# A change to a kernel

A Trainium2 kernel in raw Bass. Each change is traced through the code before it is run; then its result is given, and at the end why.

## The inputs

From the reference program:

~~~python
D_MODEL = 1024
BATCH = 1
SEQ = 256
DEPTH = 1
DEC_BATCH = 1
DEC_SEQ = 2048
PAST_LEN = 128
GRID_W = 64
EPS = 1e-6
N_HEADS = 8
N_KV_HEADS = 2
HEAD_DIM = 64
D_ATTN = N_HEADS * HEAD_DIM
D_KV = N_KV_HEADS * HEAD_DIM
Q_BLOCK = 128
ROPE_THETA = 10000.0
SSM_HEADS = 8
SSM_HEAD_DIM = 64
D_SSM = SSM_HEADS * SSM_HEAD_DIM
SSM_STATE = 64
SSM_GROUPS = 2
CONV_K = 5
CHUNK = 128
D_XBC = D_SSM + 2 * SSM_GROUPS * SSM_STATE
D_MIX = D_ATTN + D_SSM
D_IN_PROJ = D_ATTN + 2 * D_KV + D_SSM + D_XBC + 2 * SSM_HEADS
N_EGROUPS = 4
EXPERTS_PER_GROUP = 8
N_EXPERTS = N_EGROUPS * EXPERTS_PER_GROUP
TOP_K = 2
D_EXPERT = 512
MOE_BLOCK = 128
N_MOD = 6
kernel_name = "hymba_axial_gqa_bissd_hmoe_encoder"
~~~

The reference program's inputs, by name, type and shape:

~~~text
x_prompt: float32 [1, 256, 1024]
x_sample: float32 [1, 2048, 1024]
c_prompt: float32 [1, 1024]
c_sample: float32 [1, 1024]
w_ada: float32 [1, 1024, 6144]
b_ada: float32 [1, 6144]
norm1_g: float32 [1, 1024]
w_in: float32 [1, 1024, 2064]
q_norm_g: float32 [1, 64]
k_norm_g: float32 [1, 64]
attn_out_g: float32 [1, 512]
conv_w: float32 [1, 5, 1, 768]
conv_b: float32 [1, 768]
a_log: float32 [1, 2, 8]
dt_bias: float32 [1, 2, 8]
d_skip: float32 [1, 8]
ssm_norm_g: float32 [1, 512]
w_out: float32 [1, 1024, 1024]
norm2_g: float32 [1, 1024]
w_rg: float32 [1, 1024, 4]
b_rg: float32 [1, 4]
w_re: float32 [1, 4, 1024, 8]
b_re: float32 [1, 4, 8]
w1: float32 [1, 32, 1024, 512]
w3: float32 [1, 32, 1024, 512]
w2: float32 [1, 32, 512, 1024]
final_g: float32 [1024]
~~~

## The kernel

This version passes the check below. Parts that the changes do not touch are left out, as marked.

~~~python
import itertools
import math
from contextlib import ExitStack
import numpy as np
import concourse.bass as bass
from concourse import mybir
F32 = mybir.dt.float32
I32 = mybir.dt.int32
F32R = mybir.dt.float32r
ALU = mybir.AluOpType
ACT = mybir.ActivationFunctionType
AX = mybir.AxisListType
P = 128
D = 1024
KC = D // P
S_PROMPT, S_SAMPLE = 256, 2048
T = S_PROMPT + S_SAMPLE
NT = T // P
NT0 = S_PROMPT // P
ST = 256
NST = T // ST
HD = 64
NH, NKV = 8, 2
# ... lines 24 to 37 left out
NG, EG = 4, 8
NE = NG * EG
# ... lines 40 to 42 left out
MOD_FIRST, MOD_LAST, MOD_PART = 2 * D, 5 * D, 512
MOD_SIDE = 3
# ... lines 45 to 48 left out
def wait_alone(eng, sem, value, passed):
    if isinstance(value, int):
        wait(eng, sem, value)
    else:
        eng.wait_ge(sem, value)
        eng.sem_inc(passed, 1)
class Tally:
    def __init__(self, eng, sem):
        self.eng, self.sem, self.base, self.n = eng, sem, 0, 0
# ... lines 58 to 60 left out
    def link(self, instruction):
        self.done(instruction)
        self.eng.wait_ge(self.sem, self.base + self.n)
    def here(self):
        return self.base + self.n
    def at(self, base):
        self.base, self.n = base, 0
def rows_of(vector, n, length, offset=0):
    return bass.AP(tensor=vector.tensor, offset=offset, ap=[[0, n], [1, length]])
def mod_cols(start, j):
    return slice(start + j * MOD_PART, start + (j + 1) * MOD_PART)
def side_rows(j):
    return slice(j % MOD_SIDE * 32, j % MOD_SIDE * 32 + 2)
def setup_phase(nc, I, S, R):
    ctx = ExitStack()
    with ctx:
        def sb(name, shape, dt=F32):
            return ctx.enter_context(nc.sbuf_tensor(name, shape, dt))
        def sem(name):
            return ctx.enter_context(nc.semaphore(name))
        NV = 16 + 8 + 8 + TAPS * XC + XC + 4 + 4
        HALF, SIDES = MOD_PART // 2, 2
# ... lines 83 to 85 left out
        NJ = MOD_FIRST // MOD_PART
        wada = sb("w_ada_tiles", [P, 3, KC, MOD_PART])
        mod = sb("b_ada_and_mod", [P, NJ, HALF])
# ... lines 89 to 96 left out
        mod_ready, mod_done, mod_turned = sem("mod_ready"), sem("mod_done"), sem("mod_turned")
# ... lines 98 to 104 left out
        def _(sp):
            at = 0
            for src in ("c_prompt", "c_sample", "norm1_g", "norm2_g", "conv_w", "conv_b", "attn_out_g", "ssm_norm_g"):
# ... lines 108 to 112 left out
                sp.dma_start(rows[at:at + n, :], flat.rearrange("(r p) -> r p", p=P)).then_inc(rows_in, 16)
# ... lines 114 to 117 left out
            def load_ada(j):
                if j >= 3:
                    sp.wait_ge(mod_ready, j - 2)
                sp.dma_start(wada[:, j % 3], wv[:, :, mod_cols(0, j)]).then_inc(w_in_sem[j % 3], 16)
            load_ada(0)
            for h in range(SIDES):
                src = bass.AP(tensor=I["b_ada"].tensor, offset=h * HALF, ap=[[0, 2], [MOD_PART, NJ], [1, HALF]])
                sp.dma_start(mod[side(h), :, :], src).then_inc(bada_in, 16)
# ... lines 126 to 133 left out
            sp.dma_start(S["w_ada_ahead"][:, :, :], wv[:, 0:KC // 2, mod_cols(MOD_FIRST, 0)]).then_inc(S["ada_ahead_in"], 16)
# ... lines 135 to 140 left out
        def _(pe):
            def turn_x(j):
                pe.wait_ge(S["xhat_ready"], j + 1)
                for k in range(KC):
                    last = nc.tensor.transpose(ps_x[:, j, k, :], xhat[:, j, k * P:(k + 1) * P], S["ident"][:, :])
                last.then_inc(S["x_turned"], 1)
            def modulate(j):
                pe.wait_ge(w_in_sem[j % 3], 16 * (j // 3 + 1))
                wait(pe, mod_done, SIDES * (j - 1))
# ... lines 150 to 153 left out
                last.then_inc(mod_ready, 1)
            def turn_mod(j):
                pe.wait_ge(mod_done, SIDES * (j + 1))
# ... lines 157 to 184 left out
        def _(dve):
# ... lines 186 to 193 left out
            for j in range(NJ):
                dve.wait_ge(mod_ready, j + 1)
                for h in range(SIDES):
                    nc.vector.tensor_tensor(mod[side(h), j, :], ps_m[side(h), j % 2, 0:HALF], mod[side(h), j, :], ALU.add).then_inc(mod_done, 1)
            dve.wait_ge(mod_turned, NJ)
# ... lines 199 to 218 left out
def input_phase(nc, I, S, R):
    ctx = ExitStack()
    with ctx:
        def sb(name, shape, dt=F32):
            return ctx.enter_context(nc.sbuf_tensor(name, shape, dt))
        def sem(name):
            return ctx.enter_context(nc.semaphore(name))
# ... lines 226 to 243 left out
        consts_in, pool_zero = sem("consts_in"), sem("pool_zero")
# ... lines 245 to 258 left out
        def _(sp):
            def load_x(s):
                for j in range(2):
                    wait_alone(sp, xhat_ready, s * 2 - 1 + j, S["passed"])
                    sp.dma_start(x[:, j, :], I["x_sample"][0, bass.ds((s - 1) * ST + j * P, P), :]).then_inc(x_in[j], 16)
            sp.dma_start(rope[:, :, :, :], I["const_rope"]).then_inc(consts_in, 16)
            for h0, n, name in ((0, NH, "q_norm_g"), (NH, NKV, "k_norm_g")):
                src = bass.AP(tensor=I[name].tensor, offset=0, ap=[[0, P], [0, n], [1, HD]])
                sp.dma_start(gain[:, h0:h0 + n, :], src).then_inc(consts_in, 16)
            for s, p, g in steps(sp):
# ... lines 269 to 271 left out
                for j in range(2):
                    rows = bass.ds(s * ST + j * P, P)
                    wait_alone(sp, z_staged, s * 2 + j + 1, S["passed"])
                    sp.dma_start(R["z"][rows, :], zs[:, j, :]).then_inc(z_out[j], 16)
                    wait_alone(sp, q_staged, s * 2 + j + 1, S["passed"])
                    sp.dma_start(R["qT"][:, :, rows], qTs[:, :, :]).then_inc(q_out, 16)
                wait_alone(sp, conv_ready, s + 2, S["passed"])
                col = (s - 1) * ST + (CONV_BASE[1] - 2) if g else CONV_BASE[0] - 2
                sp.dma_start(conv_rows[:, :, bass.ds(col, ST)], conv[:, :, :]).then_inc(conv_stored, 16)
# ... lines 281 to 285 left out
            sp.wait_ge(conv_stored, 16 * NST)
            sp.wait_ge(q_out, 16 * NT)
            for j in range(2):
                sp.wait_ge(z_out[j], 16 * NST)
# ... lines 290 to 341 left out
        def _(pe):
            w = S["w_in"]
            def turn_x(s, j):
                pe.wait_ge(xhat_ready, s * 2 + j + 1)
                wait(pe, n1_ready, s * 2 + j)
                for k in range(KC):
                    last = nc.tensor.transpose(ps_x[:, k, :], xhat[:, j, k * P:(k + 1) * P], S["ident"][:, :])
                last.then_inc(x_turned, 1)
            def project(p, j, r, parts):
                at = 0
                for c0, n in parts:
                    for k in range(KC):
                        last = nc.tensor.matmul(ps_o[:, r, at:at + n], n1T[:, p, k, j * P:(j + 1) * P], w[:, k, c0:c0 + n],
                                                start=(k == 0), stop=(k == KC - 1))
                    at += n
# ... lines 357 to 364 left out
            def turn_qk(s, j):
                wait_alone(pe, qr_ready, s * 2 + j + 1, S["passed"])
                wait_alone(pe, q_staged, s * 2 + j, S["passed"])
# ... lines 368 to 370 left out
                wait_alone(pe, k_kept, s * 2 + j, S["passed"])
# ... lines 372 to 374 left out
            def weights(s, n):
                if isinstance(s, int) and s == 0:
                    pe.wait_ge(S["w_in_loaded"][n], 16 * len(W_IN_PARTS[n]))
            for s, p, g in steps(pe):
# ... lines 379 to 388 left out
                    wait(pe, z_staged, s * 2 + 1) if j else wait(pe, raw_ready, s * 3)
                    weights(s, 2)
                    project(p, j, 2, W_IN_PARTS[2])
                weights(s, 3)
# ... lines 393 to 402 stand in the diff
        @block.vector
        def _(dve):
            own = Tally(dve, dve_own)
            split = Tally(dve, kq_own)
# ... lines 407 to 413 left out
            def heads(s, g, j):
# ... lines 415 to 429 left out
                for part, half, fn in zip(parts, (0, 1, 1, 0), (0, 1, 0, 1)):
                    table = rope[:, bass.ds(t, 1), fn, :].rearrange("p o (a d) -> p o a d", a=2).to_broadcast([P, NQK, 2, HD // 4])
                    last = nc.vector.tensor_tensor(part, halves[:, :, :, half, :], table, ALU.mult)
                own.link(last)
                nc.vector.tensor_tensor(out[:, :, :, 0, :], parts[0], parts[1], ALU.subtract)
                nc.vector.tensor_tensor(out[:, :, :, 1, :], parts[2], parts[3], ALU.add).then_inc(qr_ready, 1)
            def keep_qk(s, j):
# ... lines 437 to 439 left out
                nc.vector.tensor_tensor(qTs[HD:P, :, :].bitcast(F32R), ps_q[0:HD, :, :], qTs[0:HD, :, :], ALU.subtract).then_inc(q_staged, 1)
                dve.wait_ge(k_turned, s * 2 + j + 1)
                cols = bass.ds(s * ST + j * P, P)
                nc.vector.tensor_scalar(S["kT1"][0:HD, :, cols], ps_k[0:HD, 0:NKV, :], 1.0, None, ALU.mult)
                split.link(nc.vector.tensor_scalar(S["kT2"][0:HD, :, cols], ps_k[0:HD, 0:NKV, :], 1.0, None, ALU.mult))
                nc.vector.tensor_tensor(S["kT2"][HD:P, :, cols], ps_k[0:HD, 0:NKV, :], S["kT2"][0:HD, :, cols].bitcast(F32),
                                        ALU.subtract).then_inc(k_kept, 1)
# ... lines 447 to 459 left out
            dve.wait_ge(consts_in, 48)
# ... lines 461 to 495 left out
def attention_phase(nc, I, S, R, g):
# ... lines 497 to 504 left out
    HALF = KT // 2
    NS = NKV * HALF
    SLOTS = 8 if g else 4
    NJ = 0 if g else (MOD_LAST - MOD_FIRST) // MOD_PART
# ... lines 509 to 513 left out
    with ctx:
        def sb(name, shape, dt=F32):
            return ctx.enter_context(nc.sbuf_tensor(f"{name}_{g}", shape, dt))
        def sem(name):
            return ctx.enter_context(nc.semaphore(f"{name}_{g}"))
        qm = sb("q_for_max", [P, 2, NH, P], F32R)
        qh = sb("q_rounded_twice", [P, 2, NH, P], F32R)
        ql = sb("q_rest_and_max", [HD + NH, 2, NH, P], F32R)
        mx = sb("part_max", [P, 2, NH, H])
        nm = sb("neg_max", [P, 2, NH])
        pf = sb("probs", [P, SLOTS, 2 * W])
        acc = sb("prob_sums", [P, 2 * W]) if HALF > 1 else None
# ... lines 526 to 534 stand in the diff
        fold = sb("fold_halves", [P, HD])
        ones = sb("two_ones", [P, 2])
        ob = sb("attn_rows", [P, 2, NH, HD])
        ps_m = ctx.enter_context(nc.psum_tensor(f"ps_max_{g}", [P, 2, 512], F32))
        ps_s = ctx.enter_context(nc.psum_tensor(f"ps_scores_{g}", [P, 2, 1024], F32))
# ... lines 540 to 547 left out
        def is_last(t):
            return isinstance(t, int) and t == NQ - 1
        def load_scan(sp):
            for name in ("dt_bias", "a_log", "d_skip"):
                sp.dma_start(S[name][:, :], rows_of(I[name], P, S[name].shape[1])).then_inc(S["ssm_smalls"], 16)
            sp.dma_start(S["masks"][:, :, :], I["const_masks"]).then_inc(S["ssm_smalls"], 16)
            rows = R["conv"].rearrange("(c p) t -> p c t", p=P)
# ... lines 555 to 559 left out
        def late(t, p, step, delay):
            back = -((step - delay) // NS) if step < delay else 0
            n = step - delay + back * NS
            if n >= NS or (isinstance(t, int) and t - back < 0):
# ... lines 564 to 570 left out
        def _(sp):
            def load(dst, t, hi, done):
                rows = slice(0, HD) if hi else slice(HD, P)
                sp.dma_start(dst.bitcast(F32), R["qT"][rows, :, bass.ds((t + first) * P, P)]).then_inc(done, 16)
            def load_for_max(t, p):
                for r in (slice(0, HD), slice(HD, P)):
                    load(qm[r, p, :, :], t, True, qm_in[p])
            def load_q(t, p):
                for r in (slice(0, HD), slice(HD, P)):
                    load(qh[r, p, :, :], t, True, q_in[p])
                load(ql[0:HD, p, :, :], t, False, q_in[p])
# ... lines 582 to 596 stand in the diff
                    wait_alone(sp, m_scores, (t + 1) * NM, S["passed"])
                    load_for_max(t + 2, p)
                if not (isinstance(t, int) and t == 0):
                    wait_alone(sp, o_taken, t * NKV, S["passed"])
                    sp.dma_start(R["mix"][bass.ds((t + first - 1) * P, P), 0:NH * HD],
                                 ob[:, 1 - p, :, :].rearrange("p h d -> p (h d)")).then_inc(stored[1 - p], 16)
            sp.wait_ge(o_taken, NQ * NKV)
# ... lines 604 to 614 stand in the diff
            def maximum(t, p, n):
                h, part = divmod(n, H)
                if n == 0:
                    pe.wait_ge(qm_in[p], (t - p) * 16 + 32)
# ... lines 619 to 655 left out
            def follow(t, p, step):
                if at := late(t, p, step, D_PV):
                    weigh(*at)
                if (at := late(t, p, step, D_TURN)) and last_of_group(at[2]):
                    turn(at[0], at[2] // HALF)
# ... lines 661 to 676 left out
            for n in range(NJ // MOD_SIDE):
                pe.wait_ge(ada_in[n], 16 * MOD_SIDE)
# ... lines 679 to 681 left out
                for k in range(KC):
                    for j in range(n * MOD_SIDE, (n + 1) * MOD_SIDE):
                        at = j * KC + k - KC // 2
                        w = wada[:, at, :] if at >= 0 else S["w_ada_ahead"][:, k, :]
                        last = nc.tensor.matmul(ps_s[side_rows(j), n, 0:MOD_PART], S["csilu"][:, k, :], w, start=(k == 0), stop=(k == KC - 1))
                last.then_inc(mod_ready, 1)
        @block.scalar
        def _(act):
# ... lines 690 to 696 left out
            def follow(t, p, step):
                if (at := late(t, p, step, D_OT)) and last_of_group(at[2]):
                    kv = at[2] // HALF
                    act.wait_ge(pv_done, at[0] * NS + at[2] + 1)
                    wait(act, o_turned, (at[0] - 1) * NKV + kv + 1)
# ... lines 702 to 709 left out
        def _(dve):
# ... lines 711 to 722 left out
            def add(t, p, n):
                kv, group, at = n // HALF, t * NKV + n // HALF, n % HALF
                whole = acc[:, :] if HALF > 1 else pf[:, slot(p, n), :]
                if HALF == 1 or at > 0:
                    dve.wait_ge(exp_done, t * NS + n + 1)
                if at == 1:
                    wait(dve, acc_ready, group)
                    nc.vector.tensor_tensor(acc[:, :], pf[:, slot(p, n - 1), :], pf[:, slot(p, n), :], ALU.add).then_inc(acc_done, 2)
                elif at > 1:
                    dve.wait_ge(acc_done, t * NS + n)
                    nc.vector.tensor_tensor(acc[:, :], acc[:, :], pf[:, slot(p, n), :], ALU.add).then_inc(acc_done, 1)
                if at == HALF - 1:
# ... lines 735 to 746 left out
            def follow(t, p, step):
                if at := late(t, p, step, D_ADD):
                    add(*at)
                if (at := late(t, p, step, D_OUT)) and last_of_group(at[2]):
                    take(at[0], at[1], at[2] // HALF)
# ... lines 752 to 755 left out
            for t, p in query_tiles(dve, NQ):
                for n in range(NS):
                    if not is_last(t):
# ... lines 759 to 761 left out
                    if n == ROW_STEP and not is_last(t):
                        spread_max(t + 1, 1 - p)
            for step in AFTER_LAST:
                follow(NQ - 1, 1, step)
            for j in range(NJ):
# ... lines 767 to 773 stand in the diff
def ssm_phase(nc, I, S, R):
    ctx = ExitStack()
    H, N2, W = SSM_H, 2 * SSM_H, D_SSM
    GW = W // SSM_G
    HG = SSM_H // SSM_G
    ACS, EA, DT, DTDE, CD, NACS = range(6)
    with ctx:
        def sb(name, shape, dt=F32):
            return ctx.enter_context(nc.sbuf_tensor(name, shape, dt))
        def sem(name):
            return ctx.enter_context(nc.semaphore(name))
# ... lines 785 to 815 left out
        def _(gp):
# ... lines 817 to 819 left out
            def split_c(c, p):
                wait_alone(gp, turned, c - 1, S["passed"])
# ... lines 822 to 825 left out
            def diag_sums(c, d):
                wait_alone(gp, bc_ready, c * 2 + d - 1, S["passed"])
# ... lines 828 to 831 left out
            def scale_x(c, p):
                wait_alone(gp, xt_ready, c + 1, S["passed"])
                wait_alone(gp, sm_ready, c + 1, S["passed"])
                wait_alone(gp, y_ready, c - 1, S["passed"])
# ... lines 836 to 855 left out
        def _(act):
# ... lines 857 to 874 left out
            def copy_chunk(c, p):
                wait_alone(act, turned, c - 1, S["passed"])
                wait_alone(act, yof_ready, c - 1, S["passed"])
# ... lines 878 to 894 left out
            def keep_back(c):
                wait_alone(act, st_ready, c + 1, S["passed"])
# ... lines 897 to 974 left out
        def _(dve):
# ... lines 976 to 1012 left out
            def stage(c, p):
                wait(dve, xd_ready, c - 1)
                wait(dve, e_ready, c * 2 - 2)
                nc.vector.tensor_scalar(sm[:, p], stats[:, bass.ds(c, 1), :, :].rearrange("p o k h -> p (o k) h"), 1.0, None, ALU.mult).then_inc(sm_ready, 1)
# ... lines 1017 to 1056 left out
def back_phase(nc, I, S, R):
# ... lines 1058 to 1062 left out
    with ctx:
        def sb(name, shape, dt=F32):
            return ctx.enter_context(nc.sbuf_tensor(name, shape, dt))
        def sem(name):
            return ctx.enter_context(nc.semaphore(name))
# ... lines 1068 to 1084 left out
        def _(sp):
# ... lines 1086 to 1090 left out
            for k in range(NT):
                sp.wait_ge(gated, k + 1)
                sp.dma_start(R["mix"][chunk(k) * P:(chunk(k) + 1) * P, W:2 * W], ym[:, k % SLOTS, :]).then_inc(stored[k % SLOTS], 16)
# ... lines 1094 to 1157 left out
def output_phase(nc, I, S, R):
    ctx = ExitStack()
    with ctx:
        def sb(name, shape, dt=F32):
            return ctx.enter_context(nc.sbuf_tensor(name, shape, dt))
        def sem(name):
            return ctx.enter_context(nc.semaphore(name))
        NR = NG + NE
        w = S["w_out"]
        wr = sb("router_w", [P, KC, NR])
        br = sb("router_b", [P, NR])
        gate = sb("gate1_rows", [P, 2, D])
        a2 = sb("scale2_rows", [P, 2, D])
        s2 = sb("shift2_rows", [P, 2, D])
        g2 = sb("norm2_row", [P, D])
# ... lines 1173 to 1178 left out
        wh = sb("w_out_rounded", [P, KC, D], F32R)
        wl = sb("w_out_rest", [P, KC, D], F32R)
# ... lines 1181 to 1183 left out
        junk = S["x_and_B"][:, KC * D + D:KC * D + 2 * D]
        st = sb("mix_stat", [P, 2, 3, 3])
        hs = sb("h_stat", [P, 2, 3])
        ps_m = ctx.enter_context(nc.psum_tensor("ps_mixT", [P, KC, P], F32))
# ... lines 1188 to 1194 stand in the diff
        h_ready, hs_ready, n2_ready, n_turned, nT_ready, r_ready, r_taken = (
            sem(n) for n in ("h_ready", "hs_ready", "n2_ready", "n_turned", "nT_ready", "r_ready", "r_taken"))
        act_own, dve_own = sem("act_own_o"), sem("dve_own_o")
        block = ctx.enter_context(nc.Block())
        SPANS = ((0, 512), (512, 768), (768, 1024))
        def is_last(t):
            return isinstance(t, int) and t == NT - 1
        def before_last(t):
            return isinstance(t, int) and t >= NT - 2
        def group(t):
            return 0 if isinstance(t, int) and t < NT0 else 1
# ... lines 1206 to 1212 stand in the diff
                src = I["x_sample"][0, bass.ds((t - NT0) * P, P), :] if group(t) else I["x_prompt"][0, t * P:(t + 1) * P, :]
                sp.dma_start(x[:, p, :], src).then_inc(x_in[p], 16)
            load_mix(0, 0)
            for name, at in (("attn_out_g", 0), ("ssm_norm_g", 512)):
                sp.dma_start(gains[:, at:at + 512], rows_of(I[name], P, 512)).then_inc(gains_in, 16)
            load_mix(1, 1)
            load_x(0, 0)
            sp.dma_start(g2[:, :], rows_of(I["norm2_g"], P, D)).then_inc(consts_in, 16)
# ... lines 1221 to 1237 stand in the diff
                wait_alone(sp, n2_ready, t + 1, S["passed"])
                sp.dma_start(R["n2"][rows, :], n2[:, p, :]).then_inc(n2_out[p], 16)
            for p in range(2):
                sp.wait_ge(h_out[p], 16 * NT // 2)
                sp.wait_ge(n2_out[p], 16 * NT // 2)
        @block.scalar
        def _(act):
            own = Tally(act, act_own)
            def mix_rms(t, p):
                act.wait_ge(m_in[p], (t - p) * 8 + 16)
# ... lines 1248 to 1256 left out
                act.wait_ge(n_turned, t + 1)
                act.activation(n2T[:, p], ps_n[:, :, :], ACT.Copy).then_inc(nT_ready, 1)
            def round_mT(t, p):
                act.wait_ge(m_turned, t + 1)
# ... lines 1261 to 1274 stand in the diff
                    mix_rms(t + 2, p)
                if not (isinstance(t, int) and t == 0):
                    take_n2T(t - 1, 1 - p)
                h_rms(t, p)
            take_n2T(NT - 1, 1)
        @block.tensor
        def _(pe):
            def turn_mix(t, p):
# ... lines 1283 to 1287 left out
                last.then_inc(m_turned, 1)
# ... lines 1289 to 1301 left out
            def project(t, p):
                pe.wait_ge(mTh_ready, t + 1)
                pe.wait_ge(mTl_ready, t)
                if isinstance(t, int) and t == 1:
                    pe.wait_ge(wh_ready, KC)
                    pe.wait_ge(wl_ready, KC)
                wait(pe, o_taken, t)
                for n in range(2):
                    for k in range(KC):
                        cols = slice(n * 512, (n + 1) * 512)
                        nc.tensor.matmul(ps_o[:, cols], mTh[:, p, k, :], wh[:, k, cols], start=(k == 0), stop=False)
                        nc.tensor.matmul(ps_o[:, cols], mTh[:, p, k, :], wl[:, k, cols], start=False, stop=False)
                        last = nc.tensor.matmul(ps_o[:, cols], mTl[:, p, k, :], wh[:, k, cols], start=False, stop=(k == KC - 1))
# ... lines 1315 to 1325 stand in the diff
                first = isinstance(t, int) and t == 0
                if not is_last(t):
                    turn_mix(t + 1, 1 - p)
                if first:
                    project_first()
                else:
                    project(t, p)
                if not first:
                    turn_n2(t - 1, 1 - p)
                if not (isinstance(t, int) and t < 2):
                    route(t - 2, p)
            turn_n2(NT - 1, 1)
# ... lines 1338 to 1340 left out
        def _(dve):
# ... lines 1342 to 1348 left out
            def rest_mT(t, p):
                dve.wait_ge(mTh_ready, t + 1)
                nc.vector.tensor_tensor(mTl[:, p], ps_m[:, :, :], mTh[:, p].bitcast(F32), ALU.subtract).then_inc(mTl_ready, 1)
# ... lines 1352 to 1358 left out
            def norm2(t, p, g):
# ... lines 1360 to 1363 left out
                own.link(nc.vector.scalar_tensor_tensor(n2[:, p, :], h[:, p, :], hs[:, p, 2:3], a2[:, g, :], ALU.mult, ALU.mult))
                nc.vector.tensor_tensor(n2[:, p, :], n2[:, p, :], s2[:, g, :], ALU.add).then_inc(n2_ready, 1)
            def take_logits(t):
                dve.wait_ge(r_ready, t + 1)
                nc.vector.tensor_tensor(S["logits"][:, bass.ds(t, 1), :], ps_r[:, 0:NR].rearrange("p (o n) -> p o n", o=1),
                                        br[:, :].rearrange("p (o n) -> p o n", o=1), ALU.add).then_inc(r_taken, 1)
# ... lines 1370 to 1390 stand in the diff
            take_logits(NT - 2)
            take_logits(NT - 1)
def load_weights(sp, I, S, e, j, names, done):
    for name in names:
        src = I[name][0, bass.ds(e, 1), :, :].rearrange("o (k p) n -> p (o k) n", p=P)
# ... lines 1396 to 1398 left out
def route_phase(nc, I, S, R):
    ctx = ExitStack()
    NR = NG + NE
    MB = TABLE_BLOCKS
    NJ = (6 * D - MOD_LAST) // MOD_PART
    with ctx:
        def sb(name, shape, dt=F32):
            return ctx.enter_context(nc.sbuf_tensor(name, shape, dt))
        def sem(name):
            return ctx.enter_context(nc.semaphore(name))
# ... lines 1409 to 1411 left out
        gk = sb("group_key", [P, 6, NT, NG])
        g1 = sb("group_scalars", [P, 12, NT])
        ek = sb("expert_key", [P, 8, NT, EG])
        big = sb("route_big", [P, 5, NT, NE])
        pre = sb("tile_prefix", [P, NT + 1, NE])
        ex = sb("expert_counts", [P, 6, NE])
        exi = sb("expert_counts_int", [P, 2, NE], I32)
# ... lines 1419 to 1423 left out
        fl = sb("expert_used", [P, 5, NE])
# ... lines 1425 to 1431 left out
        wada = sb("w_ada_last", [P, NJ, KC, MOD_PART])
        mod_row = sb("mod_last", [P, MOD_PART])
        bada = sb("b_ada_last", [P, MOD_PART])
        lane = sb("lane", [P, 1])
        lane_int = sb("lane_int", [P, 1], I32)
        per_lane = sb("lane_products", [P, 3, NE])
# ... lines 1438 to 1440 left out
        ada_in, mod_ready, mod_done = (sem(n) for n in ("ada_last_in", "mod_last_ready", "mod_last_done"))
# ... lines 1442 to 1455 left out
        def _(sp):
            sp.dma_start(rank_w[:, :], I["const_rank"]).then_inc(loaded, 16)
            sp.dma_start(ones[:, :], I["const_masks"][:, 2, :]).then_inc(loaded, 16)
            sp.dma_start(tables[:, :], rows_of(I["const_tables"], P, 12 + MB + P)).then_inc(loaded, 16)
            for j in range(NJ):
                cols = mod_cols(MOD_LAST, j)
                sp.dma_start(bada[side_rows(j), :], rows_of(I["b_ada"], 2, MOD_PART, cols.start)).then_inc(ada_in, 16)
# ... lines 1463 to 1480 left out
        def _(act):
# ... lines 1482 to 1485 left out
            for j in range(NJ):
                act.wait_ge(mod_done, j + 1)
                act.dma_start(R["mod"][:, mod_cols(MOD_LAST, j)], mod_row[side_rows(j), :]).then_inc(S["mod_out"], 16)
            act.wait_ge(S["mod_out"], 16 * NJ)
        @block.tensor
        def _(pe):
# ... lines 1492 to 1503 left out
            pe.wait_ge(ada_in, 32 * NJ)
# ... lines 1505 to 1507 left out
            last.then_inc(mod_ready, 1)
# ... lines 1509 to 1514 left out
        def _(dve):
# ... lines 1516 to 1529 left out
            V.tensor_tensor(gk[:, 2], lg, over(g1[:, 0, :], NG), ALU.subtract).then_inc(both, 1)
# ... lines 1531 to 1538 left out
            V.tensor_tensor(g1[:, 5, :], g1[:, 2, :], g1[:, 1, :], ALU.subtract).then_inc(both, 1)
# ... lines 1540 to 1586 left out
            V.tensor_copy(S["first_block"][0:1, 0:NE], ps_w[0:1, P:P + NE]).then_inc(tables_ready, 1)
# ... lines 1588 to 1605 left out
            dve.wait_ge(mod_ready, 1)
            dve.wait_ge(ada_in, 32 * NJ)
            for j in range(NJ):
                V.tensor_tensor(mod_row[side_rows(j), :], ps_g[side_rows(j), :], bada[side_rows(j), :], ALU.add).then_inc(mod_done, 1)
# ... lines 1610 to 1626 left out
def expert_phase(nc, I, S, R):
    ctx = ExitStack()
    MB = MAX_BLOCKS
    PIECES, RING, PW = 12, 4, 2048
    UP_END, DOWN_END = (3, 7), (9, 11)
    with ctx:
        def sb(name, shape, dt=F32):
            return ctx.enter_context(nc.sbuf_tensor(name, shape, dt))
        def sem(name):
            return ctx.enter_context(nc.semaphore(name))
# ... lines 1637 to 1644 left out
        wh = sb("weights_rounded", [P, RING, PW], F32R)
        wl = sb("weights_rest", [P, RING, PW], F32R)
# ... lines 1647 to 1673 left out
        def _(sp):
# ... lines 1675 to 1677 left out
            with sp.Fori(1, NE // 2) as i:
                for j in range(2):
                    before = sp.value_load(S["first_block"][0:1, bass.ds(i * 2 + j - 1, 1)], min_val=0, max_val=MB + 1)
                    e = sp.value_load(S["turn_expert"][0:1, bass.ds(i * 2 + j, 1)], min_val=0, max_val=NE - 1)
                    wait_alone(sp, up_split, before + 1, S["passed"])
                    wait_alone(sp, up_in[j], i * 32, S["passed"])
                    load_weights(sp, I, S, e, j, ("w1", "w3"), up_in[j])
                    wait_alone(sp, down_split, before + 1, S["passed"])
                    wait_alone(sp, down_in[j], i * 16, S["passed"])
                    load_weights(sp, I, S, e, j, ("w2",), down_in[j])
            for j in range(2):
                sp.wait_ge(up_in[j], 16 * NE)
                sp.wait_ge(down_in[j], 16 * NE // 2)
        @block.gpsimd
        def _(gp):
            n = pairs(gp)
            def gather(b, j, turn):
                wait_alone(gp, xg_in[j], turn * 16, S["passed"])
                nc.gpsimd.tensor_copy(idx[:, j, :].rearrange("p (a o) -> p a o", a=1), table[:, bass.ds(b, 1), :]).then_inc(idx_ready, 1)
                wait_alone(gp, idx_ready, b + 1, S["passed"])
                wait_alone(gp, turned, b * 2 - 2, S["passed"])
                gp.indirect_dma_start(xg[:, j, :], None, R["n2"], bass.IndirectOffsetOnAxis(ap=idx[:, j, 0:1], axis=0)).then_inc(xg_in[j], 16)
            def scatter(b, j, turn):
                nc.gpsimd.tensor_copy(didx[:, j, :].rearrange("p (a o) -> p a o", a=1), table[:, bass.ds(b, 1), :]).then_inc(didx_ready, 1)
                wait_alone(gp, didx_ready, b + 1, S["passed"])
                wait_alone(gp, y_taken, b * 2 + 4, S["passed"])
# ... lines 1704 to 1717 left out
            for j in range(2):
                wait_alone(gp, xg_in[j], n * 16 + (32 - 16 * j), S["passed"])
        @block.tensor
        def _(pe):
# ... lines 1722 to 1767 left out
            with pe.Fori(0, n) as i:
                b0, b1 = i * 2, i * 2 + 1
# ... lines 1770 to 1782 left out
                turn_h(b1, 1)
                down(b0, 0, i, 9)
                down(b1, 1, i, 10)
                down(b1, 1, i, 11)
                turn(b1 + 2, 1, 0, i + 1)
        @block.scalar
        def _(act):
            n = pairs(act)
            def of_block(b):
                return [table_value(act, b, k, lo, hi) for k, lo, hi in ((0, 0, 1), (1, 1, NE // 2), (2, 1, NE // 2))]
            def round_weights(i, s, buf):
                if isinstance(i, int) and s == 0:
                    act.wait_ge(up_in[0], 32)
                elif s % PIECES in (0, 4):
                    for j in range(2):
                        wait_alone(act, up_in[j], buf[1 + j] * 32, S["passed"])
                if s % PIECES in (8, 10):
                    for j in range(2):
                        wait_alone(act, down_in[j], buf[1 + j] * 16, S["passed"])
                wait_alone(act, used, i * PIECES + s + 1, S["passed"])
                act.activation(split_piece(wh, s), raw_piece(s, buf[0]), ACT.Copy).then_inc(hi_done, 1)
            def round_x(b, j, r):
                act.wait_ge(turned, b * 2 + r + 1)
                act.activation(xh[:, j, r * 4:r * 4 + 4, :], ps_x[:, :, :], ACT.Copy).then_inc(xh_done, 1)
# ... lines 1807 to 1822 left out
            round_x(0, 0, 0)
            round_x(0, 0, 1)
            with act.Fori(0, n) as i:
                b0, b1 = i * 2, i * 2 + 1
                round_x(b1, 1, 0)
                buf0 = of_block(b0)
# ... lines 1829 to 1836 stand in the diff
                round_weights(i, 8, buf0)
                round_x(b0 + 2, 0, 0)
                round_weights(i, 9, buf0)
                round_h(b0, 0)
                round_weights(i, 10, buf1)
                round_x(b0 + 2, 0, 1)
                silu(b1, 1, i, UP_END[1])
# ... lines 1844 to 1846 left out
                round_h(b1, 1)
# ... lines 1848 to 1850 left out
                take_y(b1, 1, i, 10)
                round_weights(i, 14, after)
                take_y(b1, 1, i, 11)
        @block.vector
        def _(dve):
# ... lines 1856 to 1858 left out
            def rest_weights(i, s, buf):
                dve.wait_ge(hi_done, i * PIECES + s + 1)
                nc.vector.tensor_tensor(split_piece(wl, s), raw_piece(s, buf), split_piece(wh, s).bitcast(F32), ALU.subtract).then_inc(lo_done, 1)
            def release(i, s, split):
                wait_alone(dve, lo_done, i * PIECES + s + 1, split)
            def rest_x(b, j, r):
                dve.wait_ge(xh_done, b * 2 + r + 1)
                part = slice(r * 4, r * 4 + 4)
                nc.vector.tensor_tensor(xl[:, j, part, :], ps_x[:, :, :], xh[:, j, part, :].bitcast(F32), ALU.subtract).then_inc(xl_done, 1)
# ... lines 1868 to 1870 left out
            def rest_h(b, j):
                dve.wait_ge(hh_done, b + 1)
                nc.vector.tensor_tensor(hl[:, j], ps_h[:, :, :], hh[:, j].bitcast(F32), ALU.subtract).then_inc(hl_done, 1)
# ... lines 1874 to 1880 left out
            rest_x(0, 0, 0)
            rest_x(0, 0, 1)
            with dve.Fori(0, n) as i:
                b0, b1 = i * 2, i * 2 + 1
                buf0, buf1, after = buffer_of(b0), buffer_of(b1), buffer_of(b0 + 2)
                rest_x(b1, 1, 0)
# ... lines 1887 to 1894 stand in the diff
                gate(b0, 0)
                rest_weights(i, 8, buf0)
                rest_x(b0 + 2, 0, 0)
                rest_weights(i, 9, buf0)
# ... lines 1899 to 1901 left out
                rest_x(b0 + 2, 0, 1)
                gate(b1, 1)
                rest_weights(i, 11, buf1)
                release(i, DOWN_END[1], down_split)
                rest_h(b1, 1)
# ... lines 1907 to 1911 left out
def combine_phase(nc, I, S, R, O):
    ctx = ExitStack()
    RING = 6
    with ctx:
        def sb(name, shape, dt=F32):
            return ctx.enter_context(nc.sbuf_tensor(name, shape, dt))
        def sem(name):
            return ctx.enter_context(nc.semaphore(name))
# ... lines 1920 to 1927 left out
        consts_in = sem("consts_in_c")
# ... lines 1929 to 1937 left out
        def _(sp):
            def load(t):
                wait(sp, gated, t - RING + 1)
                for k in range(2):
                    sp.dma_start(y[:, t % RING, k, :], R["y"][t * P + k * T:(t + 1) * P + k * T, :]).then_inc(y_in[t % RING], 16)
                wait(sp, res_ready, t - RING + 1)
                sp.dma_start(h[:, t % RING, :], R["h"][t * P:(t + 1) * P, :]).then_inc(h_in[t % RING], 16)
            load(0)
            sp.wait_ge(S["mod_out"], 16 * (6 * D - MOD_LAST) // MOD_PART)
            for g in range(2):
                sp.dma_start(gate[:, g, :], rows_of(R["mod"], P, D, (g * 6 + 5) * D)).then_inc(consts_in, 16)
            sp.dma_start(fg[:, :], rows_of(I["final_g"], P, D)).then_inc(consts_in, 16)
# ... lines 1950 to 1960 left out
        def _(gp):
            gp.wait_ge(consts_in, 48)
# ... lines 1963 to 1980 left out
        def _(dve):
# ... lines 1982 to 1986 left out
            for t in range(NT):
# ... lines 1988 to 1993 left out
                if t == 0:
                    dve.wait_ge(consts_in, 48)
# ... lines 1996 to 2010 left out
def program(nc, I, O):
    R = {name: nc.dram_tensor(f"scratch_{name}", shape, dt).ap() for name, shape, dt in (
        ("mod", (2, 6 * D), F32), ("qT", (P, NH, T), F32), ("z", (T, 512), F32), ("conv", (D_XBC, CONV_W), F32),
        ("mix", (T, D), F32), ("h", (T, D), F32), ("n2", (T, D), F32),
        ("y", (2 * T, D), F32))}
    S = {}
    keep = ExitStack()
    with keep:
        def sb(name, shape, dt=F32, stack=keep, side=None):
            S[name] = stack.enter_context(nc.sbuf_tensor(name, shape, dt, side=side))
        S["passed"] = keep.enter_context(nc.semaphore("passed"))
        S["pool_dma"] = {n: keep.enter_context(nc.semaphore(n)) for n in (
# ... lines 2023 to 2030 left out
        sb("dt_raw", [P, NT, 2 * SSM_H], stack=early, side="right")
        mixer = ExitStack()
        with mixer:
            sb("kT1", [HD + NH, NKV, T], F32R, stack=mixer)
            sb("kT2", [P, NKV, T], F32R, stack=mixer)
            sb("v", [P, NT, NKV * HD], stack=mixer)
            sb("w_ada_ahead", [P, KC // 2, MOD_PART], stack=mixer)
            S["ada_ahead_in"] = mixer.enter_context(nc.semaphore("ada_ahead_in"))
            with ExitStack() as first:
                sb("w_in", [P, KC, D_PROJ], stack=first)
                S["w_in_loaded"] = [first.enter_context(nc.semaphore(f"w_in_loaded{n}")) for n in range(len(W_IN_PARTS))]
                sb("x", [P, 2, D], stack=first)
                sb("xhat", [P, 2, D], stack=first)
                sb("norm_stat", [P, 2, 3], stack=first)
                sb("n1T", [P, 2, KC, ST], stack=first)
                S["x_in"] = [first.enter_context(nc.semaphore(f"x_in{j}")) for j in range(2)]
                for name in ("xhat_ready", "x_turned", "n1_ready"):
# ... lines 2048 to 2053 stand in the diff
            sb("x_and_B", [P, (XC - 1) * T], stack=out, side="right")
            sb("cT", [P, T], stack=scan, side="right")
            sb("masks", [P, 4, P], stack=scan, side="right")
            for name, width in (("dt_bias", 2 * SSM_H), ("a_log", 2 * SSM_H), ("d_skip", SSM_H)):
                sb(name, [P, width], stack=scan, side="right")
            S["ssm_in"] = [scan.enter_context(nc.semaphore(f"ssm_in{c}")) for c in range(XC)]
            S["ssm_smalls"] = scan.enter_context(nc.semaphore("ssm_smalls"))
            attention_phase(nc, I, S, R, 1)
        with out:
            S["w_out"] = S["x_and_B"][:, 0:KC * D].rearrange("p (k n) -> p k n", k=KC)
            S["w_out_loaded"] = out.enter_context(nc.semaphore("w_out_loaded"))
            with scan:
                sb("stats", [P, NT, 6, 2 * SSM_H], stack=scan)
                sb("back_states", [P, NT, D_SSM // SSM_G], stack=scan)
                sb("y", [P, NT, D_SSM], stack=scan)
                ssm_phase(nc, I, S, R)
                back_phase(nc, I, S, R)
            clear_released(nc)
            output_phase(nc, I, S, R)
# ... lines 2073 to 2075 left out
        sb("first_block", [P, 2 * NE], I32)
        sb("turn_expert", [P, NE], I32)
        S["mod_out"] = keep.enter_context(nc.semaphore("mod_last_out"))
        experts = ExitStack()
        with experts:
            sb("w13", [P, 2, 2, KC * DE], stack=experts)
            sb("w2", [P, 2, FC * D], stack=experts)
            for name in ("up_in", "down_in"):
                S[name] = [experts.enter_context(nc.semaphore(f"expert_{name}{j}")) for j in range(2)]
            with early:
                route_phase(nc, I, S, R)
            expert_phase(nc, I, S, R)
        combine_phase(nc, I, S, R, O)
def shape_constants():
# ... lines 2090 to 2092 left out
    rope = np.stack([np.cos(ang), np.sin(ang)], 1).astype(np.float32)
# ... lines 2094 to 2097 left out
    return {"const_ident": np.eye(P, dtype=np.float32),
            "const_rank": np.triu(np.ones((P, P), np.float32), 1),
            "const_tables": np.concatenate([np.arange(NG, 0, -1), np.arange(EG, 0, -1), np.arange(TABLE_BLOCKS), np.arange(P)]).astype(np.float32)[None, :],
            "const_masks": np.ascontiguousarray(np.stack([below.T, below, np.ones((P, P), np.float32), group], 1)),
            "const_rope": np.ascontiguousarray(rope.reshape(S_SAMPLE // P, P, 2, HD // 2).transpose(1, 0, 2, 3))}
def kernel(**inputs):
# ... lines 2104 to 2109 left out
    I = {name: nc.dram_tensor(f"in_{name}", a.shape, mybir.dt.from_np(a.dtype), kind="ExternalInput").ap()
         for name, a in arrays.items()}
    O = {"prompt": nc.dram_tensor("out_prompt", (1, S_PROMPT, D), F32, kind="ExternalOutput").ap(),
         "sample": nc.dram_tensor("out_sample", (1, S_SAMPLE, D), F32, kind="ExternalOutput").ap()}
# ... lines 2114 to 2116 left out
~~~

## The check

Each version is built for the chip and then run in the instruction-level simulator with its race detector on. The run must end, and the outputs must be finite and agree with the reference within bounds. A version can fail by a data race, a semaphore race, a deadlock, NaN or inf, wrong values, a read of memory that it has not written, or a refusal by the build. The simulator fills memory that was never written with NaN and refuses most reads of bytes that still belong to an earlier tile.

## Change 1, to the kernel above

~~~diff
--- before.py
+++ after.py
@@ -393,10 +393,11 @@
                 pe.wait_ge(q_taken, s * 2 + 2)
                 project_xbc(s, p, 0)
                 turn_qk(s, 1)
+                if not (isinstance(s, int) and s == NST - 1):
+                    turn_x(s + 1, 0)
                 pe.wait_ge(k_taken, s * 2 + 2)
                 project_xbc(s, p, 1)
                 if not (isinstance(s, int) and s == NST - 1):
-                    turn_x(s + 1, 0)
                     turn_x(s + 1, 1)
                 pe.wait_ge(z_staged, s * 2 + 2)
                 project_xbc(s, p, 2)
@@ -526,9 +527,9 @@
         if NJ:
             wada = sb("w_ada_rest", [P, NJ * KC - KC // 2, MOD_PART])
             bada = sb("b_ada_rest", [P, NJ // MOD_SIDE, MOD_PART])
-            mrow = sb("mod_row_rest", [P, NJ // MOD_SIDE, MOD_PART])
+            mrow = S["mod_row_rest"]
             ada_in, bada_in = [sem(f"ada_rest_in{n}") for n in range(NJ // MOD_SIDE)], sem("b_ada_rest_in")
-            mod_ready, mod_done, mod_out = sem("mod_rest_ready"), sem("mod_rest_done"), sem("mod_rest_out")
+            mod_ready = sem("mod_rest_ready")
         accf = sb("prob_sums_folded", [P, NKV, GQ, P])
         oT = sb("attn_T", [P, NKV, GQ, P])
         den = sb("denominators", [P, NKV, GQ])
@@ -582,15 +583,18 @@
             load_for_max(0, 0)
             load_q(0, 0)
             load_for_max(1, 1)
+            load_q(1, 1)
             if g:
                 load_scan(sp)
+                for j in range((MOD_LAST - MOD_FIRST) // MOD_PART):
+                    sp.dma_start(R["mod"][:, mod_cols(MOD_FIRST, j)], S["mod_row_rest"][side_rows(j), j // MOD_SIDE, :]).then_inc(S["mod_rest_out"], 16)
             wv = I["w_ada"].rearrange("l (k p) n -> p (l k) n", p=P)
             for j in range(NJ):
                 sp.dma_start(bada[side_rows(j), j // MOD_SIDE, :], rows_of(I["b_ada"], 2, MOD_PART, MOD_FIRST + j * MOD_PART)).then_inc(bada_in, 16)
                 k0 = 0 if j else KC // 2
                 sp.dma_start(wada[:, j * KC + k0 - KC // 2:(j + 1) * KC - KC // 2, :], wv[:, k0:, mod_cols(MOD_FIRST, j)]).then_inc(ada_in[j // MOD_SIDE], 16)
             for t, p in query_tiles(sp, NQ):
-                if not is_last(t):
+                if not is_last(t) and not (isinstance(t, int) and t == 0):
                     wait_alone(sp, scores, t * NS, S["passed"])
                     load_q(t + 1, 1 - p)
                 if not (isinstance(t, int) and t >= NQ - 2):
@@ -604,11 +608,8 @@
             sp.dma_start(R["mix"][(NQ + first - 1) * P:(NQ + first) * P, 0:NH * HD], ob[:, 1, :, :].rearrange("p h d -> p (h d)")).then_inc(stored[1], 16)
             for p in range(2):
                 sp.wait_ge(stored[p], 16 * NQ // 2)
-            for j in range(NJ):
-                sp.wait_ge(mod_done, j + 1)
-                sp.dma_start(R["mod"][:, mod_cols(MOD_FIRST, j)], mrow[side_rows(j), j // MOD_SIDE, :]).then_inc(mod_out, 16)
-            if NJ:
-                sp.wait_ge(mod_out, 16 * NJ)
+            if g:
+                sp.wait_ge(S["mod_rest_out"], 16 * (MOD_LAST - MOD_FIRST) // MOD_PART)
         @block.tensor
         def _(pe):
             kT1, kT2 = S["kT1"], S["kT2"]
@@ -767,7 +768,7 @@
                 dve.wait_ge(mod_ready, j // MOD_SIDE + 1)
                 dve.wait_ge(bada_in, 16 * NJ)
                 nc.vector.tensor_tensor(mrow[side_rows(j), j // MOD_SIDE, :], ps_s[side_rows(j), j // MOD_SIDE, 0:MOD_PART],
-                                        bada[side_rows(j), j // MOD_SIDE, :], ALU.add).then_inc(mod_done, 1)
+                                        bada[side_rows(j), j // MOD_SIDE, :], ALU.add)
         @block.gpsimd
         def _(gp):
             gp.memset(ones[:, :], 1.0).then_inc(ones_ready, 1)
@@ -1188,7 +1189,7 @@
         ps_n = ctx.enter_context(nc.psum_tensor("ps_n2T", [P, KC, P], F32))
         ps_o = ctx.enter_context(nc.psum_tensor("ps_out", [P, D], F32))
         ps_r = ctx.enter_context(nc.psum_tensor("ps_router", [P, 512], F32))
-        consts_in, gains_in = sem("consts_in_o"), sem("mix_gain_in")
+        consts_in, gains_in, router_in = sem("consts_in_o"), sem("mix_gain_in"), sem("router_in")
         m_in, x_in, h_out, n2_out = ([sem(f"{n}{j}") for j in range(2)] for n in ("m_in", "res_in", "h_out", "n2_out"))
         rms_ready, mn_ready, m_turned, o_ready, o_taken = (sem(n) for n in ("mix_rms_ready", "mn_ready", "m_turned", "o_ready", "o_taken_o"))
         mTh_ready, mTl_ready, wh_ready, wl_ready = (sem(n) for n in ("mT_rounded_ready", "mT_rest_ready", "w_out_rounded_ready", "w_out_rest_ready"))
@@ -1206,7 +1207,6 @@
         @block.sync
         def _(sp):
             def load_mix(t, p):
-                wait_alone(sp, m_turned, t - 1, S["passed"])
                 sp.dma_start(m[:, p, :], R["mix"][bass.ds(t * P, P), :]).then_inc(m_in[p], 16)
             def load_x(t, p):
                 wait_alone(sp, h_ready, t - 1, S["passed"])
@@ -1221,17 +1221,16 @@
             for g in range(2):
                 for dst, k in ((gate, 2), (s2, 3), (a2, 4)):
                     sp.dma_start(dst[:, g, :], rows_of(R["mod"], P, D, (g * 6 + k) * D)).then_inc(consts_in, 16)
+            load_x(1, 1)
             with nc.allow_non_contiguous_dma(reason="router weights, a few columns each"):
-                sp.dma_start(wr[:, :, 0:NG], I["w_rg"].rearrange("l (k p) n -> p (l k) n", p=P)).then_inc(consts_in, 16)
+                sp.dma_start(wr[:, :, 0:NG], I["w_rg"].rearrange("l (k p) n -> p (l k) n", p=P)).then_inc(router_in, 16)
                 for g in range(NG):
-                    sp.dma_start(wr[:, :, NG + g * EG:NG + (g + 1) * EG], I["w_re"][0, g].rearrange("(k p) n -> p k n", p=P)).then_inc(consts_in, 16)
-            sp.dma_start(br[:, 0:NG], rows_of(I["b_rg"], P, NG)).then_inc(consts_in, 16)
-            sp.dma_start(br[:, NG:NR], rows_of(I["b_re"], P, NE)).then_inc(consts_in, 16)
+                    sp.dma_start(wr[:, :, NG + g * EG:NG + (g + 1) * EG], I["w_re"][0, g].rearrange("(k p) n -> p k n", p=P)).then_inc(router_in, 16)
+            sp.dma_start(br[:, 0:NG], rows_of(I["b_rg"], P, NG)).then_inc(router_in, 16)
+            sp.dma_start(br[:, NG:NR], rows_of(I["b_re"], P, NE)).then_inc(router_in, 16)
             for t, p in query_tiles(sp, NT):
-                if not is_last(t):
+                if not is_last(t) and not (isinstance(t, int) and t == 0):
                     load_x(t + 1, 1 - p)
-                if not before_last(t):
-                    load_mix(t + 2, p)
                 rows = bass.ds(t * P, P)
                 wait_alone(sp, h_ready, t + 1, S["passed"])
                 sp.dma_start(R["h"][rows, :], h[:, p, :]).then_inc(h_out[p], 16)
@@ -1261,14 +1260,19 @@
                 wait(act, o_ready, t - 1)
                 dst = mT_first[:, :, :] if isinstance(t, int) and t == 0 else mTh[:, p]
                 act.activation(dst, ps_m[:, :, :], ACT.Copy).then_inc(mTh_ready, 1)
+            def load_mix(t, p):
+                act.dma_start(m[:, p, :], R["mix"][bass.ds(t * P, P), :]).then_inc(m_in[p], 16)
             mix_rms(0, 0)
             mix_rms(1, 1)
             round_mT(0, 0)
+            load_mix(2, 0)
             act.wait_ge(S["w_out_loaded"], 16)
             for k in range(KC):
                 act.activation(wh[:, k, :], w[:, k, :], ACT.Copy).then_inc(wh_ready, 1)
             for t, p in query_tiles(act, NT):
                 own.at(2 + t * 2 - (1 if is_last(t) else 0))
+                if not before_last(t) and not (isinstance(t, int) and t == 0):
+                    load_mix(t + 2, p)
                 if not is_last(t):
                     round_mT(t + 1, 1 - p)
                 if not before_last(t):
@@ -1315,11 +1319,12 @@
                 last.then_inc(o_ready, 1)
             def route(t, p):
                 pe.wait_ge(nT_ready, t + 1)
+                if isinstance(t, int) and t == 0:
+                    pe.wait_ge(router_in, 16 * (NG + 3))
                 wait(pe, r_taken, t)
                 for k in range(KC):
                     last = nc.tensor.matmul(ps_r[:, 0:NR], n2T[:, p, k, :], wr[:, k, :], start=(k == 0), stop=(k == KC - 1))
                 last.then_inc(r_ready, 1)
-            pe.wait_ge(consts_in, 16 * 14)
             pe.wait_ge(S["w_out_loaded"], 16)
             turn_mix(0, 0)
             for t, p in query_tiles(pe, NT):
@@ -1370,21 +1375,23 @@
             dve.wait_ge(gains_in, 32)
             norm_mix(0, 0)
             norm_mix(1, 1)
-            dve.wait_ge(consts_in, 16 * 14)
-            for g in range(2):
-                last = nc.vector.scalar_tensor_tensor(a2[:, g, :], a2[:, g, :], 1.0, g2[:, :], ALU.add, ALU.mult)
-            own.link(last)
             for t, p in query_tiles(dve, NT):
-                own.at(3 + t * 3 - (1 if is_last(t) else 0))
+                own.at((2 if isinstance(t, int) and t == 0 else 3) + t * 3 - (1 if is_last(t) else 0))
+                if isinstance(t, int) and t == 0:
+                    for k in range(KC):
+                        dve.wait_ge(wh_ready, k + 1)
+                        nc.vector.tensor_tensor(wl[:, k, :], w[:, k, :], wh[:, k, :].bitcast(F32), ALU.subtract).then_inc(wl_ready, 1)
                 if not is_last(t):
                     rest_mT(t + 1, 1 - p)
                 if not before_last(t):
                     norm_mix(t + 2, p)
                 if isinstance(t, int) and t == 0:
-                    for k in range(KC):
-                        dve.wait_ge(wh_ready, k + 1)
-                        nc.vector.tensor_tensor(wl[:, k, :], w[:, k, :], wh[:, k, :].bitcast(F32), ALU.subtract).then_inc(wl_ready, 1)
+                    dve.wait_ge(consts_in, 16 * 7)
                 residual(t, p, group(t))
+                if isinstance(t, int) and t == 0:
+                    for g in range(2):
+                        last = nc.vector.scalar_tensor_tensor(a2[:, g, :], a2[:, g, :], 1.0, g2[:, :], ALU.add, ALU.mult)
+                    own.link(last)
                 if not (isinstance(t, int) and t < 2):
                     take_logits(t - 2)
                 norm2(t, p, group(t))
@@ -1829,8 +1836,8 @@
                 round_weights(i, 3, buf0)
                 buf1 = of_block(b1)
                 round_weights(i, 4, buf1)
+                round_x(b1, 1, 1)
                 round_weights(i, 5, buf1)
-                round_x(b1, 1, 1)
                 round_weights(i, 6, buf1)
                 round_weights(i, 7, buf1)
                 silu(b0, 0, i, UP_END[0])
@@ -1887,8 +1894,8 @@
                 rest_weights(i, 3, buf0)
                 release(i, UP_END[0], up_split)
                 rest_weights(i, 4, buf1)
+                rest_x(b1, 1, 1)
                 rest_weights(i, 5, buf1)
-                rest_x(b1, 1, 1)
                 rest_weights(i, 6, buf1)
                 rest_weights(i, 7, buf1)
                 release(i, UP_END[1], up_split)
@@ -2048,6 +2055,8 @@
                     S[name] = first.enter_context(nc.semaphore(name))
                 setup_phase(nc, I, S, R)
                 input_phase(nc, I, S, R)
+            sb("mod_row_rest", [P, (MOD_LAST - MOD_FIRST) // MOD_PART // MOD_SIDE, MOD_PART], stack=mixer)
+            S["mod_rest_out"] = mixer.enter_context(nc.semaphore("mod_rest_out"))
             attention_phase(nc, I, S, R, 0)
             out, scan = ExitStack(), ExitStack()
             sb("logits", [P, NT, NG + NE], stack=early, side="right")
~~~

### Trace

1. The diff in order.
 - input_phase, tensor: `turn_x(s + 1, 0)` moves ahead of the `k_taken` wait (xhat, ps_x, x_turned).
 - attention_phase: mrow becomes `S["mod_row_rest"]`; `mod_done` and `mod_out` go.
 - attention sync: `load_q(1, 1)` is hoisted; the six mod stores move to the g=1 call and use `mod_rest_out`. The vector add loses its increment.
 - output_phase: `router_in` is split from `consts_in`; later mix loads move from sync to scalar; `load_x(1, 1)` is hoisted.
 - output tensor: the up-front consts wait goes, and `route` gets a conditional router wait.
 - output vector: the wl split comes first, a2 is formed after `residual`, and the Tally base changes.
 - expert_phase: `round_x(b1, 1, 1)` and `rest_x(b1, 1, 1)` each move before piece 5.
 - program: the mixer stack gains mod_row_rest and its semaphore.

2. Input phase. Could the earlier transpose overwrite ps_x? `wait(pe, n1_ready, s * 2 + j)` is called with s+1, j=0: value 2 at s=0, 10 at s=4, 16 at s=7. It holds the transpose until both earlier tiles have been taken out of ps_x. `xhat_ready` guards the source at 3, 11 and 17. The producers' order against `k_taken` is left out, so a cycle is not shown by the printed lines.

3. Query prefetch. `load_q(1, 1)` fills slot 1 of qh and ql, which has no earlier user in the phase. The loop skips t=0, so tile 1 is loaded once. At t=1 the load is for tile 2 in slot 0, behind scores ≥ NS. With NQ=2, t=0 is skipped and t=1 is last, so both tiles are still loaded exactly once.

4. Mod rows. MOD_LAST−MOD_FIRST is 3072, so there are 6 parts over 2 row groups. The g=0 vector block writes `mrow[side_rows(j), j // MOD_SIDE, :]` for j=0..5. The g=1 sync block reads those same rows under the same S name. The buffer lives in `mixer`, across both calls. The six stores give 96, and the wait is 16*3072//512 = 96. The add no longer increments anything, so its order before the later DMA rests on the end of the g=0 `nc.Block()`, whose code is not printed. No later printed allocation reuses the buffer before the mixer stack closes. The extra 4096 bytes per partition in g=1 are small growth.

5. Mix loads on scalar. Does dropping the `m_turned` wait expose m? `load_mix(2, 0)` follows `round_mT(0, 0)`, which has waited m_turned ≥ 1. At t=1 `load_mix(3, 1)` follows `round_mT(1, 1)` from the previous trip, with m_turned ≥ 2. At t=8 the load of tile 10 follows m_turned ≥ 9. At t=15 it loads tile 17 after m_turned ≥ 16; t=16 and 17 load nothing. The old wait for tile t+2 was m_turned ≥ t+1, the same number. A load into m_in[0] starts only after the previous one was consumed, so two transfers never share that count in flight. The Trainium skill's DMA page demands the full increment of 16, and `(t - p) * 8 + 16` gives 16, then 32 for tile 2. This closes.

6. Vector Tally. The old base had two norm_mix links plus the a2 link: 3. Now it is 2 at t=0; norm_mix, a2 and norm2 take it to 6, and the base at t=1 is 3+3 = 6. At t=16 it is 51; with no norm_mix it ends at 53, and the last base is 3+51−1 = 53. The counts agree.

7. Constants. g2 plus six mod rows is 7 transfers, matching `consts_in, 16 * 7` before `residual` reads gate. a2 is linked before norm2 reads it. The wl split before rest_mT needs only wh_ready, which scalar completes before `round_mT(1, 1)`; no cycle appears there in the printed code.

8. Router weights. wr has 1+NG transfers and br has 2, in total 7 = NG+3, so the value is right. Is the wait ever emitted? It stands inside `route` under `if isinstance(t, int) and t == 0:`. The loop calls `route(t - 2, p)` unless t is an int below 2. Tile 0 is therefore routed on trip t=2. The argument is an int only if `query_tiles` yields 2 as a Python int.

9. What does `query_tiles` yield? Its body is left out. `group(t)` returns 0 only for an int below NT0=2, so tiles 0 and 1 must be ints. `before_last` needs 16 and 17 as ints. `bass.ds`, the `isinstance` tests and the `(t - p) * 8` forms show a runtime loop over pairs between them. Every printed special case concerns t=0, t=1, or the last two. Nothing asks for tile 2 to be peeled, which points to a runtime loop starting at 2. In that case `t - 2` is a runtime expression, the test is false while the kernel is being built, and the router_in wait never exists. The later int calls would pass 14 or above, never 0.

10. Can another line close it? The matmul in `route` reads `wr[:, k, :]`. Its other waits are nT_ready and r_taken, neither of which follows from the router DMAs. The removed `pe.wait_ge(consts_in, 16 * 14)` was the tensor queue's printed cover. Vector's old 14-transfer wait is now 7, all on another semaphore. h_ready, x_in and n2_out come from other transfers; the Trainium skill says that two DMAs are not ordered even on the same engine or queue. `take_logits` reads br after r_ready, which carries no router wait either. The first accesses to wr are unordered with their loads.

11. Expert swap. Both engines move the x half before piece 5; the hi_done and lo_done counts keep their piece order, and xh_done and xl_done keep theirs. PE lines are left out, so its turn order cannot be checked; piece 4 already belongs to block b1, which suggests its transposes precede that use.

12. Weighing. Certain counts close; the mod_row_rest handoff rests on the Block end. The standing fault is the router wait tied to an int 0 that the loop's form very likely never passes. The slow, small-run router loads may finish in time, but nothing orders them with the tensor reads, so the race detector would be expected to report a data race. Residual doubt lies in the unseen `query_tiles`.

Verdict before the run: it fails with a data race (chance of passing: 21 in 100).

### Result

The version failed with a data race.

~~~text
RaceCondition: Single-core race (core 0)
READ(router_w) without proper synchronization with prior op WRITE(router_w) that updates router_in to 16, but this READ only waited on router_in >= 0. The prior op is SDMA packets on HWDGE queue of SP (qSPDynamicHW) engines 0,1,2,3,4,5,6,7,8,9,10,11,12,13,14,15 (#266 on engine 0).
Prior Instruction I-7646 :  SP DMACopy out=[dt.float32@router_w_set:[[288, 128], [36, 8], [1, 4]]] in=[dt.float32@in_w_rg_set:[[4, 128], [512, 8], [1, 4]]] queue=qSPDynamicHW mode=Copy oob_is_err=True cce_op=AluOpType.bypass single_packet=False ant_dge_precooked=True  update:S[router_in]+=16
Current Instruction I-8075 :  PE Matmult wait:S[r_taken]>=R[PE_tmp_8072] out=[dt.float32@ps_router_set:[[512, 128], [1, 36]]] in=[dt.float32@router_w_set:[[288, 128], [1, 36]], dt.float32@n2_T_set:[[2048, 128], [1, 128]]] start_tensor_calc=True stop_tensor_calc=False tile_size=(128, 128) tile_position=(0, 0) 
~~~

## Trying a fix

Step 8, with steps 9 and 10, found this fault. I-8075, the first router matmul, waits for `r_taken` against a register, but only `router_in >= 0` covers I-7646's write. One PE wait on a trip with an integer t, before any `route`, covers wr, and br through `r_ready`.

~~~diff
--- before.py
+++ after.py
@@ -1320,6 +1320,4 @@
             def route(t, p):
                 pe.wait_ge(nT_ready, t + 1)
-                if isinstance(t, int) and t == 0:
-                    pe.wait_ge(router_in, 16 * (NG + 3))
                 wait(pe, r_taken, t)
                 for k in range(KC):
@@ -1338,4 +1336,6 @@
                 if not first:
                     turn_n2(t - 1, 1 - p)
+                if isinstance(t, int) and t == 1:
+                    pe.wait_ge(router_in, 16 * (NG + 3))
                 if not (isinstance(t, int) and t < 2):
                     route(t - 2, p)
~~~

The wait is emitted on trip 1, before `route` for tile 0. Its 112 equals the seven router loads, which sync issues before its tile loop, so it should add no cycle. `take_logits` reads br after `r_ready`, hence after the wait. The remaining risk is a fault hidden behind this one, chiefly the expert phase's moved x half: the left-out tensor lines may turn it only after piece 5. That order likely holds. Chance of passing: 84 in 100.

The patched version passed the check.

The run confirms that a wait on trip 1 orders the reads of `wr`, and that the moved expert halves pass with it; no hunk was tested alone, and the patched version was not run on a chip. The patch cures the fault and keeps the change. The wait stands earlier than the first `route` needs it: trip 2's `turn_mix`, `project` and `turn_n2` also stand behind it. An unconditional wait in `route` would come after those calls, and would hold back the routing and what follows it on the tensor queue.

## Why change 1 failed

The deciding rules are that a Python test is settled while the kernel is built, which the code shows, and that a DMA's data has landed only once its full completion count has arrived, which the Trainium skill's DMA page states. Before the change, `pe.wait_ge(consts_in, 16 * 14)` protected these lines. A chip would be exposed to stale weights, though late timing may hide it; not run.

The trace in hindsight. The forecast before the first run was right, and by the real cause; steps 8, 9 and 10 decided it. One detail of step 10 is wrong: it lists `h_ready` among the signals that come from transfers, but sync waits on it before storing `h`, so it marks computed rows. The conclusion about the first read of `wr` stands.

Step 9 rested on the left-out body of `query_tiles`; the register in the reported wait settles that doubt. Step 4 rested on the unprinted end of the Block, and steps 2 and 11 on left-out lines. Those places stand unchanged in the patched version, so the check accepts them. The `br` read in step 10 is not named by the message; the patched version orders that read through `r_ready`.

To carry over. When a one-time wait moves behind an `isinstance(t, int) and t == 0` test inside a helper, check which calls pass a Python int 0. An offset such as `t - 2` in a partly peeled loop can mean that the wait is never emitted.
